# A change to a kernel

A Trainium2 kernel in raw Bass. Each change is traced through the code before it is run; then its result is given, and at the end why.

## The inputs

From the reference program:

~~~python
D_MODEL = 1024
BATCH = 1
SEQ = 512
DEPTH = 1
DEC_BATCH = 8
DEC_SEQ = 4
PAST_LEN = 256
PAGE_SIZE = 128
RET_HEADS = 4
RET_DK = 128
RET_DV = 128
RET_WIDTH = RET_HEADS * RET_DV
RET_CHUNK = 128
MOBA_HEADS = 8
MOBA_DH = 64
MOBA_WIDTH = MOBA_HEADS * MOBA_DH
MOBA_BLOCK = 256
MOBA_TOPK = 3
MOBA_QBLOCK = 128
N_GROUPS = 4
EXPERTS_PER_GROUP = 8
N_EXPERTS = N_GROUPS * EXPERTS_PER_GROUP
EXPERT_TOPK = 2
EXPERT_HIDDEN = 128
ALPHA = (2 * DEPTH) ** 0.25
BETA = (8 * DEPTH) ** -0.25
LN_EPS = 1e-5
W_IN = 4 * RET_WIDTH + 3 * MOBA_WIDTH + 2 * D_MODEL
kernel_name = "hybrid_retention_moba_hmoe_step"
F32 = jnp.float32
~~~

The reference program's inputs, by name, type and shape:

~~~text
x_prompt: float32 [1, 512, 1024]
x_sample: float32 [8, 4, 1024]
cache_k: float32 [1, 20, 128, 8, 64]
cache_v: float32 [1, 20, 128, 8, 64]
state_ret: float32 [1, 8, 4, 128, 128]
page_table: int32 [8, 2]
w_in: float32 [1, 1024, 5632]
b_merge: float32 [1, 2048]
gn_g: float32 [1, 512]
w_br_ret: float32 [1, 512, 1024]
w_br_moba: float32 [1, 512, 1024]
w_out: float32 [1, 1024, 1024]
ln1_g: float32 [1, 1024]
ln1_b: float32 [1, 1024]
w_router_group: float32 [1, 1024, 4]
b_router_group: float32 [1, 4]
w_router_expert: float32 [1, 4, 1024, 8]
b_router_expert: float32 [1, 4, 8]
w_exp_gate: float32 [1, 32, 1024, 128]
w_exp_up: float32 [1, 32, 1024, 128]
w_exp_down: float32 [1, 32, 128, 1024]
ln2_g: float32 [1, 1024]
ln2_b: float32 [1, 1024]
~~~

## The kernel

This version passes the check below. Parts that the changes do not touch are left out, as marked.

~~~python
from contextlib import ExitStack
import numpy as np
import concourse.bass as bass
from concourse import mybir
F32 = mybir.dt.float32
F32R = mybir.dt.float32r
I32 = mybir.dt.int32
U32 = mybir.dt.uint32
ALU = mybir.AluOpType
ACT = mybir.ActivationFunctionType
AX = mybir.AxisListType.X
P = 128
D = 1024
KD = D // P
NP, NS = 512, 32
T = NP + NS
HALF = T // 2
TT = NP // P + 1
SB, SL = 8, 4
# ... lines 20 to 23 left out
NE, NG, EPG = 32, 4, 8
CAP = 64
PAIRS = NE // 2
SLOTS = 12
OVT = (2 * T) // CAP + 1
OVP = (OVT + 1) // 2
COLS = PAIRS + OVP
EVEN = COLS + COLS % 2
EMPTY = 2048
ROW0 = 2 * NP + CAP + NS
# ... lines 34 to 41 left out
_CW = [("ident", P), ("dist", 512),
# ... lines 43 to 45 left out
       ("before", P), ("ones", P), ("iota", P), ("fold2", CAP), ("i4", NG), ("i8", EPG), ("e64", NE), ("tokid", 2 * TT), ("valid", TT), ("iv", OVT), ("eps", 1)]
# ... lines 47 to 52 left out
def constants():
# ... lines 54 to 61 left out
    put("iota", P, np.tile(p, (P, 1)))
# ... lines 63 to 65 left out
    ks = float(P) ** -0.5
# ... lines 67 to 79 left out
    s_of, h_of, q_of = p // NS, p % NS // SL, p % SL
    slope = np.array(SLOPES)[h_of]
    past = slope[:, None] * (np.arange(PAST)[None, :] - (PAST + q_of)[:, None])
    new = [np.where((j[None, :] // SL == 4 * g + s_of[:, None]) & (q_of[:, None] >= j[None, :] % SL),
# ... lines 84 to 86 left out
    put("fold", P, (s_of * SL + q_of)[:, None] == np.arange(4 * SL)[None, :])
    put("fold2", P, p[:, None] % CAP == np.arange(CAP)[None, :])
    put("i4", P, np.tile(np.arange(NG), (P, 1)))
    put("i8", P, np.tile(np.arange(EPG), (P, 1)))
    put("e64", P, np.tile(CAP * np.arange(NE), (P, 1)))
    tok = p[:, None] + P * np.arange(TT)[None, :]
    put("tokid", P, np.stack([np.where(tok < T, tok + c_ * T - EMPTY, 0) for c_ in range(2)], 1))
# ... lines 94 to 99 left out
        self.eng, self.sem, self.n = eng, sem, 0
# ... lines 101 to 108 left out
def hybrid_step(nc, xT_d, x_d, w_tiles, w_out_d, w_router, b_router, b_merge, gn_g, ln1_g, ln1_b, ln2_g, ln2_b,
# ... lines 110 to 112 left out
    with ExitStack() as ctx:
        def sb(name, shape, dt=F32):
            return ctx.enter_context(nc.sbuf_tensor(name, shape, dt))
        def sem(name):
            return ctx.enter_context(nc.semaphore(name))
# ... lines 118 to 137 left out
            return arena[0:rows, base:base + a * b].rearrange("p (a b) -> p a b", a=a)
        pt = tile3(OM, 2, 1280)
        tm = arena[:, TM:TM + 5 * 2560].rearrange("p (g t n) -> p g t n", g=5, t=TT)
        xT = tile3(XT, KD, T)
        fm = tile3(FM, 16, T)
        rk_t, rv_t, rg_t, mv_t = (tm[:, g] for g in (RK, RV, RG, MV))
        x_tm = tile3(0, TT, D)
        def expert(s):
            if s >= 8:
                return (cst[:, P:P + EW], scratch[:, 2048:2048 + EW],
                        w_ring[:, :, :].rearrange("p a n -> p (a n)")[:, 0:EW], arena[:, 0:EW])[s - 8]
            at = RING + (s + 5) % 8 * EW
            return arena[:, at:at + EW]
        xa_hi, xa_lo = under(0, [("xa_hi", [P, KD, T]), ("xa_lo", [P, KD, T])])
        oh_lo, oh_hi = under(0, [("slot_in_pair", [P, 2 * TT, P]), ("pair_of_slot", [P, 2 * TT, EVEN])])
        earlier, = under(6912, [("earlier", [P, 2 * P])])
        sel_t, = under(4096, [("selected", [P, TT, NE])])
        sel = sel_t[:]
        wo_late, m_hi = under(0, [("w_out_late", [P, 3, 2, D]), ("merged_hi", [P, 2, KD, P])])
        work = sb("work", [P, 2 * KD * T])
        def wo_part(k, lo):
            return wo_early[:, k, lo, :] if k < 5 else wo_late[:, k - 5, lo, :]
        def wo_raw(k):
            return arena[:, WO + (2 * k + 1) * D:WO + (2 * k + 2) * D] if k < 5 else work[:, (2 * k - 9) * D:(2 * k - 8) * D]
        merged = tile3(XT, KD, T)
        kv_s = tile3(XT, 4, 1024)
        rst = arena[:, XT + 4096:XT + 4352].rearrange("p (u v) -> p u v", u=2)
        xgT = work[:, 2048:4096].rearrange("p (u k t) -> p u k t", u=2, k=KD)
        yo = work[:, 4352:6400].rearrange("p (u n) -> p u n", u=2)
# ... lines 167 to 172 stand in the diff
        xg = [work[:, 0:1024], work[:, 1024:2048], w_ring[:, 3, :], work[:, 7168:8192]]
        w_hi2, w_lo2 = under(CO["cmask"][0], [("w_hi2", [P, D]), ("w_lo2", [P, D])])
        assert CO["cmask"][0] + 2 * D <= CO["sdecay"][0]
        cst = sb("cst", [P, NCONST])
        wr = sb("wr", [P, KD, NG + NE])
        br = sb("br", [P, NG + NE])
        bm = sb("bm", [P, 16])
        w_hi0, w_lo0 = under(3072, [("w_hi0", [P, D]), ("w_lo0", [P, D])])
        w_hi, w_lo = [w_hi0, w_hi1, w_hi2], [w_lo0, w_lo1, w_lo2]
        scratch = sb("scratch", [P, 5120])
        small = sb("small", [P, 2, 9])
        lg_m = scratch[:, 0:2560].rearrange("p (u n) -> p u n", u=2)
        sd = scratch[:, 2560:3584].rearrange("p (u n) -> p u n", u=2)
        past_st = cst[:, CO["room"][0]:CO["room"][0] + 6 * P].rearrange("p (u c v) -> p u c v", u=2, c=3)
        qbd = scratch[:, 3840:4864].rearrange("p (c q) -> p c q", c=4)
        qds = scratch[:, 4864:4992].rearrange("p (h q) -> p h q", h=RH)
        sds = scratch[:, 4992:5120].rearrange("p (h q) -> p h q", h=RH)
        st = tile3(TM, 16, P)
        om_s = arena[:, TM + 2048:TM + 2560]
        bt = w_ring[:, 2, :].rearrange("p (u n) -> p u n", u=2)
        vm = w_ring[:, 3, 0:512].rearrange("p (s v) -> p s v", s=4)
        qm = w_ring[:, 3, 512:1024].rearrange("p (s h q) -> p s h q", s=4, h=RH)
        spare = FM + 16 * T
        kd4, rv4, rg4, xs = (arena[:, spare + n * P:spare + (n + 1) * P] for n in range(4))
        pt_n = tile3(spare + 512, 3, P)
        oTs = tile3(spare + 896, 4, NS)
        lg_s = sb("lg_s", [P, NS + PAST])
        scaled_id = lg_s[:, 0:P]
        stack_s = lg_s[0:3 * NS, P:P + NS]
# ... lines 202 to 209 left out
        rtr = work[:, 4096:6400]
        logs = work[:, 6700:6700 + TT * 36].rearrange("p (t n) -> p t n", t=TT)
# ... lines 212 to 222 left out
        past_f, tok_f, sixty_f = (work[:, at:at + COLS] for at in (6656, 6688, 6720))
# ... lines 224 to 229 left out
        ps = ctx.enter_context(nc.psum_tensor("ps", [P, 8, 512], F32))
        def C(name, rows=P):
            o, w = CO[name]
            return cst[0:rows, o:o + w]
        ident = C("ident")
# ... lines 235 to 282 left out
        s_gsq = sem("group_std_ready")
        s_gn = sem("branch_rows_ready")
        s_ot = sem("branch_transposed")
        s_otc = sem("branch_copied")
        s_cgs = sem("gates_ready")
        s_cbu = sem("branches_used")
        s_mg = sem("merged_ready")
        s_wo = [sem(f"w_out_loaded{k}") for k in range(KD)]
        s_woh = sem("w_out_high_parts")
        s_wol = sem("w_out_low_parts")
        s_mh = sem("merged_high_parts")
        s_ml = sem("merged_low_parts")
        s_x = sem("x_rows_loaded")
        s_ln1 = sem("ln1_loaded")
        s_ln2 = sem("ln2_loaded")
        s_yh = sem("sample_y_half_done")
        s_xh = sem("sample_x1_half_ready")
        s_y = sem("y_done")
        s_yu = sem("y_used")
        s_var = sem("variance_ready")
        s_std = sem("std_ready")
        s_x1 = sem("x1_ready")
        s_x1s = sem("x1_stored")
        s_x1t = sem("x1_transposed")
        s_x1c = sem("x1_copied")
        s_lg = sem("router_logits_ready")
        s_gexp_i = sem("router_exp_in")
        s_gexp = sem("router_exp_done")
        s_tri = sem("rank_matrices_ready")
# ... lines 312 to 317 stand in the diff
        s_e = [sem(f"expert_gate_up_loaded{s}") for s in range(SLOTS)]
        s_ed = [sem(f"expert_down_loaded{s}") for s in range(SLOTS)]
        s_gx = [sem(f"tokens_gathered{u}") for u in range(4)]
        s_xt = sem("tokens_transposed")
        s_xc = sem("tokens_copied")
        s_gu = sem("gate_up_done")
        s_sl = sem("silu_done")
        s_h = sem("hidden_ready")
        s_ht = sem("hidden_transposed")
        s_hc = sem("hidden_copied")
        s_dn = sem("down_done")
        s_ye = sem("expert_rows_evacuated")
        s_ys = [sem(f"expert_rows_stored{u}") for u in range(2)]
        s_ovi = sem("overflow_index_ready")
        s_ovg = sem("overflow_gathered")
        s_ovw = sem("overflow_weights")
        s_ovs = sem("overflow_stored")
        s_ovd = sem("overflow_row_done")
        s_yl = sem("last_rows_evacuated")
        s_row = sem("slot_rows_ready")
        s_yg = [sem(f"rows_loaded{t}") for t in range(TT)]
        s_wt = sem("choice_weights_ready")
        s_wc = sem("choice_weights_stacked")
        s_dg = sem("weight_diagonals_ready")
        s_fz = sem("rows_summed")
        s_cen = sem("rows_centred")
        s_rs = sem("row_scales_ready")
        s_nrm = sem("rows_scaled")
        s_fin = sem("final_ready")
# ... lines 347 to 365 left out
        ORDER = ([("S", ("inner",))] + moba(0) + [("S", ("samp", 0))] + O("cross", 0) + inv(0) + skv(0)
                 + [("R", ("samp", 0))] + turned_head(0, 0) + ret(0) + turned_head(0, 1)
                 + moba(1) + O("pv", 0) + [("T", ("samp", 0))] + inv(1) + O("reto", 0) + O("sampv", 0) + ret(1)
                 + turned_head(1, 0) + O("reto", 1) + turned_head(1, 1) + O("sel", 0)
# ... lines 370 to 373 left out
                 + [("N", ("std",)), ("N", ("rows",)), ("V", (1,)), ("W", (1,))] + O("sel", 1) + [("G", (0,))]
# ... lines 375 to 417 left out
        def _(sp):
# ... lines 419 to 506 left out
                load_tile(m)
                if m == 12:
                    sp.wait_ge(s_otc, TT + 1)
                    sp.wait_ge(s_out, 32)
                if 12 <= m <= 20 and m % 2 == 0:
                    load_wo((m - 12) // 2)
            sp.wait_ge(s_tile, M_OF[("b", KD - 1)] + 1)
            for k in range(5, KD):
                load_wo(k)
            sp.wait_ge(s_tile, 3 * KD)
            sp.wait_ge(s_sto, 32)
            sp.dma_start(x_tm[:, 0:4, :], x_d[0:NP].rearrange("(t p) n -> p t n", p=P)).then_inc(s_x, 16)
            sp.dma_start(x_tm[0:NS, 4, :], x_d[NP:T]).then_inc(s_x, 16)
            sp.wait_ge(s_mg, 10)
            sp.dma_start(ln_g, ln1_g.partition_broadcast(P)).then_inc(s_ln1, 16)
            sp.dma_start(ln_b, ln1_b.partition_broadcast(P)).then_inc(s_ln1, 16)
            GU = 2 * D
            def load_parts(s, rows):
                sp.dma_start(expert(s)[:, 0:GU], rows[:, 0:GU]).then_inc(s_e[s], 16)
                sp.dma_start(expert(s)[:, GU:EW], rows[:, GU:EW]).then_inc(s_ed[s], 16)
            for s in range(3):
                load_parts(s, experts_d[s])
            for s in (10, 8, 9):
                load_parts(s, experts_d[s])
            for t in range(TT):
                if t == TT - 1:
                    sp.wait_ge(s_y, TT)
                    for s in range(3, 8):
                        load_parts(s, experts_d[s])
# ... lines 536 to 542 stand in the diff
            def next_experts(n):
                return [e + SLOTS for e in (2 * n, 2 * n + 1) if e + SLOTS < NE]
            def refill_down(n):
                sp.wait_ge(s_dn, n + 1)
                for e in next_experts(n):
                    sp.dma_start(expert(e % SLOTS)[:, GU:EW], experts_d[e][:, GU:EW]).then_inc(s_ed[e % SLOTS], 16)
            for n in range(11):
                sp.wait_ge(s_gu, n + 2)
                for e in next_experts(n):
                    sp.dma_start(expert(e % SLOTS)[:, 0:GU], experts_d[e][:, 0:GU]).then_inc(s_e[e % SLOTS], 16)
                if n > 0:
                    refill_down(n - 1)
            refill_down(10)
            sp.wait_ge(s_dn, 12)
            sp.dma_start(x_tm[:, 0:3], x1_d[0:3 * P].rearrange("(t p) n -> p t n", p=P)).then_inc(s_x, 16)
            sp.dma_start(ln_g, ln2_g.partition_broadcast(P)).then_inc(s_ln2, 16)
            sp.dma_start(ln_b, ln2_b.partition_broadcast(P)).then_inc(s_ln2, 16)
            sp.wait_ge(s_nov, 1)
            nov = sp.value_load(ev_i[0:1, 2 * OVP:2 * OVP + 1], min_val=0, max_val=OVP)
            with sp.If(nov > 0):
                with sp.Fori(0, nov) as i:
                    sp.wait_ge(s_dn, PAIRS + i)
                    for s in range(2):
                        e = sp.value_load(ev_i[0:1, bass.ds(2 * i + s, 1)], min_val=0, max_val=NE - 1)
                        sp.dma_start(expert(s), experts_d[bass.ds(e, 1)].rearrange("o p n -> (o p) n")
                                     ).then_inc(s_ovw, 16)
            for u in range(2):
                sp.wait_ge(s_ys[u], 16 * PAIRS // 2)
            sp.wait_ge(s_ovd, nov + 1)
            LAST = (4, 0, 1, 2, 3)
            for t in LAST:
                for g in range(2):
# ... lines 575 to 577 left out
                    else:
                        at = 2 * NP + g * CAP
                        sp.dma_start(x_tm[(g + 1) * NS:(g + 2) * NS, t, :], rows_d[at:at + NS]).then_inc(s_yg[t], 16)
            sp.wait_ge(s_fin, 1)
            sp.dma_start(y_sample.rearrange("b l n -> (b l) n"), x_tm[0:NS, 4, :]).then_inc(s_out, 16)
            for t in range(4):
# ... lines 584 to 587 left out
                sp.dma_start(y_prompt[0, t * P:(t + 1) * P, :], x_tm[:, t, :]).then_inc(s_out, 16)
# ... lines 589 to 594 left out
        def _(pe):
# ... lines 596 to 603 left out
            def project_split(b, bank, half, x_hi, x_lo, first=False):
                for k in range(KD):
                    if first and k % (KD // XQ) == 0:
# ... lines 607 to 612 left out
            def group(i, token_major):
                for j in range(4):
# ... lines 615 to 617 left out
                    project_split(j % 2, 2 * (j % 2), 0, xa_hi, xa_lo, first=j == 0 and token_major)
# ... lines 619 to 700 left out
            def products(jb):
# ... lines 702 to 750 left out
                else:
                    g = jb[1]
                    pe.wait_ge(s_ou, done("sampv", g))
                    for c in range(4):
                        m = mm(ps[:, b, c * 16:(c + 1) * 16], om_s[:, c * P:(c + 1) * P], C("fold"), start=True, stop=True)
# ... lines 756 to 768 left out
            def turn_rows(t):
# ... lines 770 to 774 left out
                else:
                    pe.wait_ge(s_ou, done("sel", 1))
# ... lines 777 to 833 left out
            def turn_x1(t):
                r = P if t < 4 else NS
                pe.wait_ge(*((s_x1, t + 1) if t < 4 else (s_xh, 1)))
                pe.wait_ge(s_x1c, t)
                for k in range(KD):
                    if t == 4 and k == 4:
                        pe.wait_ge(s_x1, t + 1)
                    m = tr(ps[:, 4 + k // 4, (k % 4) * P:(k % 4) * P + r], x_tm[0:r, t, k * P:(k + 1) * P], r)
                m.then_inc(s_x1t, 1)
            def router(t):
                r = P if t < 4 else NS
                pe.wait_ge(s_x1c, t + 1)
# ... lines 846 to 867 left out
                        mm(out, hi, wo_part(k, 1)[:, cols], start=False, stop=False)
                        m = mm(out, lo, wo_part(k, 0)[:, cols], start=False, stop=k == KD - 1)
                    if half == 0 and t > 1:
                        router(t - 2)
                m.then_inc(s_y, 1)
                if t == 1:
                    pe.wait_ge(s_cbu, 9)
                turn_x1(t - 1)
            router(TT - 2)
            turn_x1(TT - 1)
            router(TT - 1)
            pe.wait_ge(s_cbu, 9)
            def stay_active(n):
                for _ in range(n):
                    mm(ps[:, 3, 0:P], ident, ident, start=True, stop=True)
            stay_active(17)
            pe.wait_ge(s_msk, 1)
            pe.wait_ge(s_tri, 1)
            before, ones = earlier[:, 0:P], earlier[:, P:2 * P]
            rank_of = ps[:, 7, 0:(TT + 1) * NE].rearrange("p (t e) -> p t e", t=TT + 1)
            mm(rank_of[:, 0], before, sel[:, 0], start=True, stop=True)
            for s in range(TT):
                mm(rank_of[:, s + 1:TT + 1], ones, sel[:, s:s + 1].to_broadcast([P, TT - s, NE]),
                   start=s == 0, stop=False, skip_group_check=True)
            mm(rank_of[:, 1:TT], before, sel[:, 1:TT], start=False, stop=True, skip_group_check=True
               ).then_inc(s_pre, 1)
            pe.wait_ge(s_wt, 1)
            for g in range(2):
                for c in range(2):
                    mm(ps[c * CAP:(c + 1) * CAP, 5, g * TT:(g + 1) * TT], ident[:, g * CAP:(g + 1) * CAP], wts[:, c, :],
# ... lines 898 to 910 stand in the diff
                for k in range(KD):
                    m = tr(ps[:, k // 4, (k % 4) * P:(k % 4 + 1) * P], xg[u][:, k * P:(k + 1) * P], P)
                m.then_inc(s_xt, 1)
            def gate_up(slots, u, loaded):
                for s in range(2):
                    pe.wait_ge(*loaded(s))
                for k in range(KD):
                    for s in range(2):
                        m = mm(ps[s * CAP:(s + 1) * CAP, 2 + u, 0:2 * P], xgT[:, u, k, s * CAP:(s + 1) * CAP],
                               wgu(slots[s], k), start=k == 0, stop=k == KD - 1)
                m.then_inc(s_gu, 1)
            def turn_hidden(n, u):
                pe.wait_ge(s_h, n + 2)
                tr(ps[:, 2 + u, 2 * P:3 * P], hid[:, u], P).then_inc(s_ht, 1)
            def down(n, slots, u, loaded=True):
                pe.wait_ge(s_hc, n + 1)
                for s in range(2) if loaded else ():
                    pe.wait_ge(s_ed[slots[s]], 16 * ((2 * n + s) // SLOTS + 1))
                pe.wait_ge(s_ye, n + 1)
                for half in range(2):
                    for s in range(2):
# ... lines 932 to 945 stand in the diff
            down(PAIRS - 1, pair_slots(PAIRS - 1), 1)
            pe.wait_ge(s_nov, 1)
            nov = pe.value_load(ev_i[0:1, 2 * OVP:2 * OVP + 1], min_val=0, max_val=OVP)
            with pe.If(nov > 0):
                with pe.Fori(0, nov) as i:
                    pe.wait_ge(s_ovg, 16 * (i + 1))
                    pe.wait_ge(s_xc, PAIRS + 1 + i)
                    for k in range(KD):
                        m = tr(ps[:, k // 4, (k % 4) * P:(k % 4 + 1) * P], xg[0][:, k * P:(k + 1) * P], P)
                    m.then_inc(s_xt, 1)
                    pe.wait_ge(s_xc, PAIRS + 2 + i)
                    gate_up((0, 1), 0, lambda s: (s_ovw, 32 * (i + 1)))
                    turn_hidden(PAIRS + i, 0)
                    pe.wait_ge(s_ye, PAIRS + i + 2)
                    down(PAIRS + i, (0, 1), 0, loaded=False)
            pe.wait_ge(s_dg, 1)
            pe.wait_ge(s_yl, 1)
            pe.wait_ge(s_ye, PAIRS + nov + 2)
            pe.wait_ge(s_x, 48)
            def scaled_x1(t):
                for half in range(2):
                    mm(ps[:, 2 * t + half, :], scaled_id, x_tm[:, t, half * 512:(half + 1) * 512], start=True, stop=True,
                       skip_group_check=True)
            for t in range(3):
                scaled_x1(t)
            for _ in range(8):
                mm(ps[:, 7, 0:P], ident, ident, start=True, stop=True)
            for t in (4, 0, 1, 2, 3):
                if t == 2:
# ... lines 975 to 977 left out
                for half in range(2):
                    cols = slice(half * 512, (half + 1) * 512)
                    if t == 4:
                        m = mm(ps[0:NS, 6 + half, :], stack_s, x_tm[0:3 * NS, t, cols], start=True, stop=True)
                        continue
                    for g in range(2):
                        m = mm(ps[g * CAP:(g + 1) * CAP, 2 * t + half, :], dg[:, g, t], picked[:, t, g, cols],
# ... lines 985 to 987 left out
        def _(act):
# ... lines 989 to 1023 left out
            def biases(p):
# ... lines 1025 to 1028 left out
                for u in range(2):
                    m = A(bt[:, u], C("dist"), ACT.Identity, scale=SLOPES[2 * p + u])
# ... lines 1031 to 1072 left out
            for kind, jb in ORDER:
# ... lines 1074 to 1082 left out
                elif kind == "O" and jb == ("sel", 1):
                    act.wait_ge(s_ou, done("sel", 1))
                    act.wait_ge(s_qs, 1)
                    A(o_r[:, M_HI:M_HI + 4, NP:T], oTs, ACT.Identity).then_inc(s_otc, 1)
                elif (kind, jb) == ("N", ("std",)):
                    act.wait_ge(s_gst, 1)
                    A(gstd[:], gmv[:, :, 1], ACT.Sqrt, bias=C("eps")).then_inc(s_gsq, 1)
# ... lines 1090 to 1107 left out
            def merged_high(t, k0=0, k1=KD):
# ... lines 1109 to 1111 left out
                A(m_hi[:, t % 2, k0:k1, 0:r], merged[:, k0:k1, t * P:t * P + r], ACT.Identity).then_inc(s_mh, 1)
# ... lines 1113 to 1126 left out
            def std(n, r):
                act.wait_ge(s_var, n + 1)
                A(lsd[0:r, n:n + 1], lmv[0:r, n % 2, 1:2], ACT.Sqrt, bias=C("eps", r)).then_inc(s_std, 1)
            for t in range(TT):
# ... lines 1131 to 1139 left out
                m.then_inc(s_x1c, 1)
# ... lines 1141 to 1145 left out
            def copy_tokens(n, u):
                act.wait_ge(s_xt, n + 1)
# ... lines 1148 to 1166 left out
            act.wait_ge(s_dn, PAIRS)
            act.wait_ge(s_ys[1], 16 * (PAIRS // 2 - 1))
# ... lines 1169 to 1171 left out
            with act.If(nov > 0):
                with act.Fori(0, nov) as i:
                    copy_tokens(PAIRS + 1 + i, 0)
                    silu(PAIRS + i, 0)
                    copy_hidden(PAIRS + i, 0)
            for i, t in enumerate((4, 0, 1, 2, 3)):
                r = P if t < 4 else NS
                std(TT + i, r)
                if t != 3:
                    act.wait_ge(s_cen, i + 1)
                    act.wait_ge(s_rs, i + 1)
                    A(x_tm[0:r, t, :], x_tm[0:r, t, :], ACT.Identity, scale=lsd[0:r, TT + i:TT + i + 1]).then_inc(s_nrm, 1)
        @block.gpsimd
        def _(pool):
# ... lines 1186 to 1198 left out
            for h in range(RH):
                k = rk_t[:, 0:4, h * P:(h + 1) * P]
                pv.tensor_tensor(k, k, C("kdec").rearrange("p (h t) -> p h t", h=RH)[:, h, :].unsqueeze(2)
                                 .to_broadcast([P, 4, P]), ALU.mult)
                m = pv.tensor_scalar(rk_t[0:NS, 4, h * P:(h + 1) * P], rk_t[0:NS, 4, h * P:(h + 1) * P],
                                     C("kdec_s", NS)[:, h:h + 1], None, ALU.mult)
# ... lines 1205 to 1207 left out
            pv.tensor_tensor(rg_t[:, 0:4, :], rg_t[:, 0:4, :], gng.unsqueeze(1).to_broadcast([P, 4, G]), ALU.mult)
# ... lines 1209 to 1211 left out
            ch.link(pv.tensor_tensor(qds, fm[:, 4 * FM_OF[RQ]:4 * FM_OF[RQ] + 4, NP:T],
                                     C("qdec_s").rearrange("p (h q) -> p h q", h=RH), ALU.mult))
            for c in range(4):
                m = pv.tensor_tensor(qbd[:, c].rearrange("p (s h q) -> p s h q", s=SB, h=MH),
                                     fm[:, 4 * FM_OF[MQ] + c, NP:T].rearrange("p (s q) -> p s q", s=SB)
                                     .unsqueeze(2).to_broadcast([P, SB, MH, SL]),
                                     C("headmask").rearrange("p (c h) -> p c h", c=4)[:, c].unsqueeze(1).unsqueeze(3)
                                     .to_broadcast([P, SB, MH, SL]), ALU.mult)
            m.then_inc(s_qs, 1)
            def mask_samples(g):
                bcol = C("bcol").rearrange("p (b q) -> p b q", b=SB)
                for s in range(4):
                    m = pv.tensor_tensor(qm[:, s], qds, bcol[:, 4 * g + s:4 * g + s + 1, :].to_broadcast([P, RH, NS]),
                                         ALU.mult)
                m.then_inc(s_qm, 1)
                pv.tensor_tensor(vm, rv4.unsqueeze(1).to_broadcast([P, 4, P]),
                                 C("brow")[:, 4 * g:4 * g + 4].unsqueeze(2).to_broadcast([P, 4, P]), ALU.mult
                                 ).then_inc(s_vm, 1)
            pool.wait_ge(s_sp, 28)
            pool.wait_ge(s_mv, 16 * 12)
            mask_samples(0)
            pool.wait_ge(s_o, done("cross", 0))
            pool.wait_ge(s_s, used(("skv", 0, 3)))
            mask_samples(1)
            pool.wait_ge(s_x1s, 16 * TT)
            pool.wait_ge(s_idx, 1)
            def gather(dst, at, done):
                pv.indirect_dma_start(dst, None, x1_d, bass.IndirectOffsetOnAxis(at.bitcast(U32), 0),
                                      bounds_check=T - 1, oob_is_err=False).then_inc(done, 16)
            def scatter(at, src, done):
                pv.indirect_dma_start(rows_d, bass.IndirectOffsetOnAxis(at.bitcast(U32), 0), src, None,
                                      bounds_check=ROWS - 1, oob_is_err=False).then_inc(done, 16)
            def send_rows(n):
                pool.wait_ge(s_ye, n + 3)
# ... lines 1246 to 1253 stand in the diff
                    pool.wait_ge(s_row, 1)
                if n >= 6:
                    send_rows(n - 6)
            for n in range(PAIRS - 5, PAIRS):
                send_rows(n)
            pool.wait_ge(s_nov, 1)
            nov = pool.value_load(ev_i[0:1, 2 * OVP:2 * OVP + 1], min_val=0, max_val=OVP)
            with pool.If(nov > 0):
                with pool.Fori(0, nov) as i:
                    pool.wait_ge(s_xt, PAIRS + 1 + i)
                    pool.wait_ge(s_ovi, i + 1)
                    pool.wait_ge(s_idle, 2 * i + 1)
                    pool.wait_ge(s_ovd, i + 1)
                    pv.tensor_tensor(idle[:], C("eps"), C("eps"), ALU.add).then_inc(s_idle, 1)
                    gather(xg[0], idx_o[:], s_ovg)
                    pool.wait_ge(s_ye, PAIRS + i + 3)
                    pool.wait_ge(s_idle, 2 * i + 2)
                    pv.tensor_tensor(idle[:], C("eps"), C("eps"), ALU.add).then_inc(s_idle, 1)
                    scatter(row_o[:], yo[:, 0], s_ovs)
                    pool.wait_ge(s_ovs, 16 * (i + 1))
                    pool.wait_ge(s_idle, 2 * i + 3)
                    pv.tensor_tensor(idle[:], C("eps"), C("eps"), ALU.add).then_inc(s_ovd, 1)
            for i, t in enumerate((4, 0, 1, 2)):
                r = P if t < 4 else NS
                pool.wait_ge(s_nrm, i + 1)
                pv.tensor_tensor(x_tm[0:r, t, :], x_tm[0:r, t, :], ln_b[0:r], ALU.add).then_inc(s_fin, 1)
        @block.vector
        def _(dve):
            v = nc.vector
# ... lines 1283 to 1288 left out
            def split_weights(b, j, loaded, split_before, done):
# ... lines 1290 to 1292 left out
                v.tensor_tensor(w_lo[b][:], w_ring[:, j, :], w_hi[b][:].bitcast(F32), ALU.subtract).then_inc(done, 1)
            split_weights(0, 0, 16, 0, s_sp)
            for q in range(XQ):
# ... lines 1296 to 1298 left out
                v.tensor_tensor(xa_lo[:, k, :], xT[:, k, :], xa_hi[:, k, :].bitcast(F32), ALU.subtract
# ... lines 1300 to 1311 left out
            for n in range(20, 26):
                dve.wait_ge(s_proj, n + 1)
                split_weights(n % 2, (n + 2) % 4, 16 * ((n + 2) // 4 + 1), n + 2, s_sp)
                if n < 24:
# ... lines 1316 to 1319 left out
                    q, decay = fm[:, 4 * FM_OF[RQ] + h, :], C("qdec")[:, h * HALF:(h + 1) * HALF]
# ... lines 1321 to 1326 left out
            def scores(jb):
                bank = s_bank(jb)
                dve.wait_ge(s_s, used(jb))
                if jb[0] == "inner":
                    m = v.tensor_tensor(sds[0:NS], ps[0:NS, bank, 0:RH * NS].rearrange("p (h q) -> p h q", h=RH),
                                        C("sdecay", NS).rearrange("p (h q) -> p h q", h=RH), ALU.mult)
                elif jb[0] == "moba":
# ... lines 1334 to 1338 left out
                    m = v.tensor_tensor_reduce(logit(u, qb), ps[:, bank, 0:w], bt[:, u, 512 - w:512], -1.0, BIG,
                                               ALU.add, ALU.min, nmax[:, at:at + 1])
                elif jb[0] == "samp":
# ... lines 1342 to 1344 left out
                    m = v.tensor_tensor_reduce(lg_s[:], ps[:, bank, 0:NS + PAST], C("sbias")[:, NS * g:NS * g + NS + PAST],
                                               -1.0, BIG, ALU.add, ALU.min, nmax_s)
                elif jb[0] == "ret":
# ... lines 1348 to 1350 left out
                    m = v.tensor_tensor(sd[:, h % 2].rearrange("p (c n) -> p c n", c=4),
                                        ps[:, bank, :].rearrange("p (c n) -> p c n", c=4),
                                        C("cmask").rearrange("p (h n) -> p h n", h=RH)[:, h:h + 1, :]
                                        .to_broadcast([P, 4, P]), ALU.mult)
                else:
# ... lines 1356 to 1358 left out
                    m = v.scalar_tensor_tensor(s_, s_, float(GAMMAS[h] ** SL),
                                               ps[:, bank, :].rearrange("p (b v) -> p b v", b=4), ALU.mult, ALU.add)
# ... lines 1361 to 1372 left out
            def products(jb):
                bank = o_bank(jb)
                dve.wait_ge(s_o, O_IDX[jb] + 1)
                if jb[0] == "pv":
                    p = jb[1]
                    dve.wait_ge(s_ohm, p + 1)
                    m = v.tensor_tensor(o_r[:, M_LO + p, 0:NP], ps[:, bank, :], o_r[:, M_HI + p, 0:NP].bitcast(F32),
                                        ALU.subtract)
# ... lines 1381 to 1385 left out
                elif jb[0] == "rets":
# ... lines 1387 to 1392 left out
                    for c in range(1, 4):
                        m = v.scalar_tensor_tensor(state[:, c] if c < 3 else rst[:, h % 2], state[:, c - 1],
                                                   float(GAMMAS[h] ** P), ps[:, bank, c * P:(c + 1) * P],
                                                   ALU.mult, ALU.add)
                        if c < 3:
                            ch.link(m)
                elif jb[0] == "cross":
                    if jb[1] == 0:
                        m = v.tensor_copy(xs, ps[:, bank, 0:P])
                    else:
                        m = v.tensor_tensor(xs, xs, ps[:, bank, 0:P], ALU.add)
                elif jb[0] == "sampv":
                    if jb[1] > 0:
                        dve.wait_ge(s_o, done("sel", 0))
                    m = v.scalar_tensor_tensor(om_s.rearrange("p (h d) -> p h d", h=MH),
                                               ps[:, bank, :].rearrange("p (h d) -> p h d", h=MH), ssum_s,
                                               C("own").unsqueeze(2).to_broadcast([P, MH, DH]), ALU.mult, ALU.mult)
# ... lines 1410 to 1423 left out
            def norm_rows():
# ... lines 1425 to 1430 left out
                for h in range(RH):
                    o, n = rk_t[:, 3, h * P:(h + 1) * P], 4 * h + 3
                    m = v.tensor_scalar(o, o, gstd[:, n:n + 1], gmv[:, n, 0:1], ALU.mult, ALU.add)
# ... lines 1434 to 1439 left out
                ch.link(v.tensor_scalar(xs, xs, gmv[:, n, 0:1], gstd[:, n:n + 1], ALU.subtract, ALU.mult))
                v.tensor_tensor(xs, xs, rg4, ALU.mult).then_inc(s_gn, 1)
            def split_tile(m):
                if m < 2:
                    dve.wait_ge(s_hi, 28 + m + 1)
                    v.tensor_tensor(w_lo[w_buf(m)][:], w_ring[:, m % 4, :], w_hi[w_buf(m)][:].bitcast(F32), ALU.subtract
# ... lines 1446 to 1452 left out
            def turned_rows(t):
# ... lines 1454 to 1456 left out
                v.tensor_tensor(o_r[:, R_LO:R_LO + 4, cols], ps[:, x_bank(t), 0:4 * r].rearrange("p (c n) -> p c n", c=4),
                                o_r[:, R_HI:R_HI + 4, cols].bitcast(F32), ALU.subtract).then_inc(s_olo, 1)
# ... lines 1459 to 1473 left out
            v.tensor_tensor(o_r[:, M_LO:M_LO + 4, NP:T], oTs, o_r[:, M_HI:M_HI + 4, NP:T].bitcast(F32), ALU.subtract
                            ).then_inc(s_olo, 1)
            def merge(n):
# ... lines 1477 to 1485 left out
                v.tensor_tensor(mg, mg, tb, ALU.add).then_inc(s_mg, 1)
            def wo_low(k):
                dve.wait_ge(s_woh, k + 1)
                v.tensor_tensor(wo_part(k, 1), wo_raw(k), wo_part(k, 0).bitcast(F32), ALU.subtract).then_inc(s_wol, 1)
            def merged_low(t, n, k0=0, k1=KD):
                cols = slice(t * P, t * P + (P if t < 4 else NS))
                dve.wait_ge(s_mh, n)
                low = m_lo[:, k0:k1, cols] if t < 4 else m_hi[:, t % 2, :, NS:2 * NS]
                v.tensor_tensor(low, merged[:, k0:k1, cols],
                                m_hi[:, t % 2, k0:k1, 0:P if t < 4 else NS].bitcast(F32), ALU.subtract).then_inc(s_ml, 1)
# ... lines 1496 to 1518 left out
            for t in range(TT):
                r = P if t < 4 else NS
                z = x_tm[0:r, t, :]
                for q in range(2):
# ... lines 1523 to 1527 left out
                    m = v.scalar_tensor_tensor(z[:, cols], z[:, cols], ALPHA, ps[0:r, 2 * (t % 2) + q, :], ALU.mult, ALU.add)
                    if t == 4:
                        ch.link(m)
                        m = v.tensor_tensor(z[:, cols], z[:, cols], ps[NS:2 * NS, 2 * (t % 2) + q, :], ALU.add)
# ... lines 1532 to 1545 left out
                ch.link(v.scalar_tensor_tensor(z, z, lmv[0:r, t % 2, 0:1], ln_g[0:r], ALU.subtract, ALU.mult))
                inverse_std(t, r)
                if t == 4:
                    v.scalar_tensor_tensor(z[:, 0:512], z[:, 0:512], lsd[0:r, t:t + 1], ln_b[0:r, 0:512], ALU.mult, ALU.add
                                           ).then_inc(s_xh, 1)
                    v.scalar_tensor_tensor(z[:, 512:D], z[:, 512:D], lsd[0:r, t:t + 1], ln_b[0:r, 512:D], ALU.mult, ALU.add
                                           ).then_inc(s_x1, 1)
                else:
                    v.scalar_tensor_tensor(z, z, lsd[0:r, t:t + 1], ln_b[0:r], ALU.mult, ALU.add).then_inc(s_x1, 1)
            L = ch.link
            tt_, ts_, tr_ = v.tensor_tensor, v.tensor_scalar, v.tensor_reduce
            def tmp(o, *shape):
                n = int(np.prod(shape))
                a = rtr[:, o:o + n]
                if len(shape) == 2:
                    a = a.rearrange("p (a b) -> p a b", a=shape[0])
                elif len(shape) == 3:
                    a = a.rearrange("p (a b c) -> p a b c", a=shape[0], b=shape[1])
                return a
            s1, s2 = tmp(160, TT, NG, EPG), tmp(320, TT, NG, EPG)
            es4 = tmp(480, TT, NG, EPG)
            pos, ge = tmp(640, TT, NE), tmp(800, TT, NE)
            e5 = [tmp(960 + 40 * k, TT, EPG) for k in range(5)]
            g5 = [tmp(1160 + 20 * k, TT, NG) for k in range(4)]
            f5 = [tmp(1300 + 5 * k, TT) for k in range(12)]
            c32 = [tmp(1400 + 32 * k, NE) for k in range(5)]
            ev = tmp(1600, OVT, NE)
            evs = tmp(2250, 54)
            v.memset(tmp(1400, NE), 1.0)
# ... lines 1575 to 1578 left out
            tt_(logs[:, 0:4], lp[:, 0:4], br[:].unsqueeze(1).to_broadcast([P, 4, 36]), ALU.add)
            L(tt_(logs[0:NS, 4], lp[0:NS, 4], br[0:NS], ALU.add))
            def bc(a, n):
                return a.unsqueeze(2).to_broadcast([P, TT, n])
            def first_max(src, ramp, n, peak, eq, low, onehot):
                L(tr_(peak, src, AX, ALU.max))
                L(tt_(eq, src, bc(peak, n), ALU.is_ge))
                L(v.scalar_tensor_tensor(eq, eq, -64.0, C(ramp).unsqueeze(1).to_broadcast([P, TT, n]),
                                         ALU.mult, ALU.add))
                L(tr_(low, eq, AX, ALU.min))
                L(tt_(onehot, eq, bc(low, n), ALU.is_equal))
            gl = logs[:, :, 0:NG]
            el = logs[:, :, NG:NG + NE].rearrange("p t (g e) -> p t g e", g=NG)
            gmax, m1, m2, low, gsum, w1 = f5[0:6]
            first_max(gl, "i4", NG, gmax, g5[0], low, g5[1])
            tt_(dgl, gl, bc(gmax, NG), ALU.subtract).then_inc(s_gexp_i, 1)
            L(tt_(g5[2], g5[1], bc(C("valid"), NG), ALU.mult))
            L(tt_(es4, el, g5[1].unsqueeze(3).to_broadcast([P, TT, NG, EPG]), ALU.mult))
            es, es2, oh1, oh2, eq8 = e5
            L(tr_(es, es4.rearrange("p t g e -> p t e g"), AX, ALU.add))
            first_max(es, "i8", EPG, m1, eq8, low, oh1)
            L(v.scalar_tensor_tensor(es2, oh1, -BIG, es, ALU.mult, ALU.add))
            first_max(es2, "i8", EPG, m2, eq8, low, oh2)
            tt_(dm, m2, m1, ALU.subtract).then_inc(s_gexp_i, 1)
            for s_, oh in ((s1, oh1), (s2, oh2)):
                m = tt_(s_, oh.unsqueeze(2).to_broadcast([P, TT, NG, EPG]),
                        g5[2].unsqueeze(3).to_broadcast([P, TT, NG, EPG]), ALU.mult)
            L(m)
            flat = "p t g e -> p t (g e)"
            tt_(sel, s1.rearrange(flat), s2.rearrange(flat), ALU.add).then_inc(s_msk, 1)
            dve.wait_ge(s_gexp, 1)
            L(tr_(gsum, dgl, AX, ALU.add))
            dve.wait_ge(s_gexp, 2)
            L(ts_(w1, dm, 1.0, None, ALU.add))
            L(tt_(w1, w1, gsum, ALU.mult))
            L(v.reciprocal(wts[:, 0, :], w1))
# ... lines 1615 to 1622 stand in the diff
            L(tt_(over, tot.unsqueeze(2).to_broadcast([P, NE, more]),
                  C("e64")[:, 1:more + 1].unsqueeze(1).to_broadcast([P, NE, more]), ALU.is_gt))
            L(tr_(nov_, over, AX, ALU.add))
            tt_(pos, rank, C("e64").unsqueeze(1).to_broadcast(b32), ALU.add)
            L(v.tensor_tensor_scan(incl, one, nov_, 0.0, ALU.mult, ALU.add))
            L(v.scalar_tensor_tensor(off, incl, float(NE - 1), nov_, ALU.add, ALU.subtract))
            L(v.scalar_tensor_tensor(off, off, float(CAP), C("e64"), ALU.mult, ALU.subtract))
            L(v.scalar_tensor_tensor(ge, rank, float(CAP), off.unsqueeze(1).to_broadcast(b32), ALU.is_ge, ALU.mult))
            L(tt_(pos, pos, ge, ALU.add))
            both = tmp(160, 2, TT * NE)
            at = tmp(1600, 2, TT * NE)
            slf = tmp(1300, 2 * TT)
            L(tt_(at, pos.rearrange("p t e -> p (t e)").unsqueeze(1).to_broadcast([P, 2, TT * NE]), both, ALU.mult))
            L(tr_(slf, at.rearrange("p c (t e) -> p (c t) e", t=TT), AX, ALU.add))
            L(v.tensor_copy(slot_i[:].rearrange("p c t -> p (c t)"), slf))
            lo_i, hi_i = lohi[:, 0], lohi[:, 1]
            ts_(lo_i, slot_i[:], P - 1, None, ALU.bitwise_and)
            L(ts_(hi_i, slot_i[:], 7, None, ALU.logical_shift_right))
            lof, hif = tmp(2230, 2, TT), tmp(2240, 2, TT)
            eq_hi = work[:, 2048:2048 + 2 * TT * EVEN].rearrange("p (n q) -> p n q", n=2 * TT)
            v.tensor_copy(lof, lo_i)
            L(v.tensor_copy(hif, hi_i))
            for c in range(2):
                o = slice(c * TT, (c + 1) * TT)
                v.tensor_tensor(oh_lo[:, o], C("iota").unsqueeze(1).to_broadcast([P, TT, P]),
                                lof[:, c].unsqueeze(2).to_broadcast([P, TT, P]), ALU.is_equal)
                L(v.tensor_tensor(eq_hi[:, o], C("iota")[:, 0:EVEN].unsqueeze(1).to_broadcast([P, TT, EVEN]),
                                  hif[:, c].unsqueeze(2).to_broadcast([P, TT, EVEN]), ALU.is_equal))
                v.tensor_tensor(oh_hi[:, o], eq_hi[:, o],
                                C("tokid")[:, c * TT:(c + 1) * TT].unsqueeze(2).to_broadcast([P, TT, EVEN]),
# ... lines 1653 to 1655 left out
            ts_(row_f[:], held, float(EMPTY), None, ALU.add)
            L(ts_(past_f, held, float(T - EMPTY), float(T), ALU.is_ge, ALU.mult))
            L(tt_(tok_f, row_f[:], past_f, ALU.subtract))
            L(v.tensor_copy(idx_i[:], tok_f))
            ts_(idx_i[0:1], tok_f[0:1], float(T - 1), None, ALU.min).then_inc(s_idx, 1)
            ts_(past_f, held, float(T - EMPTY), float(CAP), ALU.is_ge, ALU.mult)
# ... lines 1662 to 1664 left out
            L(v.scalar_tensor_tensor(row_f[:], sixty_f, float(CAP), tok_f, ALU.mult, ALU.add))
            L(tt_(row_f[:], row_f[:], past_f, ALU.add))
            L(v.scalar_tensor_tensor(row_f[0:1], C("iota", 1)[:, 0:COLS], float(ROW0), row_f[0:1], ALU.add, ALU.min))
            v.tensor_copy(row_i[:], row_f[:]).then_inc(s_row, 1)
            i1 = incl[0:1]
            L(tt_(ev[0:1], i1.unsqueeze(1).to_broadcast([1, OVT, NE]),
                  C("iv", 1).unsqueeze(2).to_broadcast([1, OVT, NE]), ALU.is_le))
            L(tr_(evs[0:1, 0:OVT], ev[0:1], AX, ALU.add))
            L(v.memset(ev_i[:], 0))
            L(ts_(ev_i[0:1, 0:OVT], evs[0:1, 0:OVT], float(NE - 1), None, ALU.min))
            L(ts_(evs[0:1, 32:32 + OVP], C("iota", 1)[:, 0:OVP], 2.0, incl[0:1, NE - 1:NE], ALU.mult, ALU.is_lt))
            L(tr_(evs[0:1, 50:51], evs[0:1, 32:32 + OVP], AX, ALU.add))
# ... lines 1677 to 1684 left out
            tt_(dg, C("fold2").unsqueeze(1).unsqueeze(2).to_broadcast([P, 2, 4, CAP]),
                wcol[:, 0:2 * TT].rearrange("p (g t) -> p g t", g=2)[:, :, 0:4].unsqueeze(3).to_broadcast([P, 2, 4, CAP]),
# ... lines 1687 to 1709 left out
            expert_rows(PAIRS - 1, 1, lambda: dve.wait_ge(s_ys[1], 16 * (PAIRS // 2 - 1)), halves=1)
            dve.wait_ge(s_nov, 1)
            nov = dve.value_load(ev_i[0:1, 2 * OVP:2 * OVP + 1], min_val=0, max_val=OVP)
            with dve.If(nov > 0):
                with dve.Fori(0, nov) as i:
                    dve.wait_ge(s_ovd, i + 1)
                    v.tensor_copy(row_o[:], row_i[:, bass.ds(PAIRS + i, 1)])
                    v.tensor_copy(idx_o[:], idx_i[:, bass.ds(PAIRS + i, 1)]).then_inc(s_ovi, 1)
                    hidden(PAIRS + i, 0)
                    def free():
                        dve.wait_ge(s_ys[0], 16 * PAIRS // 2)
                        dve.wait_ge(s_ovd, i + 1)
                    expert_rows(PAIRS + i, 0, free)
# ... lines 1723 to 1730 left out
            def centre(i, t):
# ... lines 1732 to 1734 left out
                for q in range(2):
                    cols = slice(q * 512, (q + 1) * 512)
                    m = v.scalar_tensor_tensor(x_tm[0:r, t, cols], ps[0:r, b + q, :], lmv[0:r, n % 2, 0:1],
                                               ln_g[0:r, cols], ALU.subtract, ALU.mult)
# ... lines 1739 to 1747 left out
            z = x_tm[:, 3, :]
            v.scalar_tensor_tensor(z, z, lsd[:, 2 * TT - 1:2 * TT], ln_b, ALU.mult, ALU.add).then_inc(s_cen, 1)
def kernel(x_prompt, x_sample, cache_k, cache_v, state_ret, page_table, w_in, b_merge, gn_g, w_br_ret, w_br_moba,
# ... lines 1751 to 1761 left out
    at = dict(zip((RQ, RK, RV, RG, MQ, MK, MV), range(0, 7 * G, G)))
    order = [w[:, at[g]:at[g] + G] for g in (MK, RK, RV, RG, MV, RQ, MQ)] + [w[:, 7 * G:7 * G + D]]
    first = tiles(np.concatenate(order, 1))
# ... lines 1765 to 1772 left out
    arrays = {
        "xT": c(x.T.reshape(KD, P, T).transpose(1, 0, 2)),
        "x": c(x),
        "w_tiles": c(np.concatenate([first, both], 0)),
# ... lines 1777 to 1801 left out
~~~

## The check

Each version is built for the chip and then run in the instruction-level simulator with its race detector on. The run must end, and the outputs must be finite and agree with the reference within bounds. A version can fail by a data race, a semaphore race, a deadlock, NaN or inf, wrong values, a read of memory that it has not written, or a refusal by the build. The simulator fills memory that was never written with NaN and refuses most reads of bytes that still belong to an earlier tile.

## Change 1, to the kernel above

~~~diff
--- before.py
+++ after.py
@@ -167,6 +167,7 @@
         sg = work[:, 6400:6656].rearrange("p (u n) -> p u n", u=2)
         hid = work[:, 6656:6912].rearrange("p (u n) -> p u n", u=2)
         hidT = work[:, 6912:7168].rearrange("p (u n) -> p u n", u=2)
+        oh_first = work[:, 7168:7168 + TT * P].rearrange("p (t c) -> p t c", t=TT)
         picked = arena[:, RING:RING + 8 * D].rearrange("p (t g n) -> p t g n", t=4, g=2)
         dg = work[:, 8192:8704].rearrange("p (g t n) -> p g t n", g=2, t=4)
         w_ring = sb("w_ring", [P, 4, D])
@@ -312,6 +313,7 @@
         s_msk = sem("selection_ready")
         s_pre = sem("ranks_ready")
         s_oh = sem("slot_onehots_ready")
+        s_of = sem("first_pair_onehots_ready")
         s_ohu = sem("slot_onehots_used")
         s_idx = sem("slot_tokens_ready")
         s_nov = sem("overflow_count_ready")
@@ -536,7 +538,7 @@
                 sp.wait_ge(s_x1, t + 1)
                 rows = P if t < 4 else NS
                 sp.dma_start(x1_d[t * P:t * P + rows], x_tm[0:rows, t, :]).then_inc(s_x1s, 16)
-            sp.wait_ge(s_gx[0], 16)
+            sp.wait_ge(s_xt, 1)
             sp.wait_ge(s_x1t, TT)
             sp.wait_ge(s_x1s, 16 * TT)
             load_parts(11, experts_d[11])
@@ -898,13 +900,21 @@
                        start=True, stop=True, skip_group_check=True)
             mm(ps[NS:2 * NS, 5, 2 * TT:2 * TT + 1], ident[:, 0:NS], wts[:, 0, TT - 1:TT], start=True, stop=True,
                skip_group_check=True).then_inc(s_wc, 1)
-            stay_active(17)
+            def gather_first(k0, k1):
+                for k in range(k0, k1):
+                    for t in range(TT):
+                        r = P if t < 4 else NS
+                        m = mm(ps[:, k // 4, (k % 4) * P:(k % 4 + 1) * P], x_tm[0:r, t, k * P:(k + 1) * P],
+                               oh_first[0:r, t, :], start=t == 0, stop=t == TT - 1)
+                return m
+            pe.wait_ge(s_of, 1)
+            gather_first(0, 5)
             for n in range(2 * TT):
                 if n % TT == 0:
                     pe.wait_ge(s_oh, n // TT + 1)
                 m = mm(ps[:, 6, 256:256 + EVEN], oh_lo[:, n], oh_hi[:, n], start=n == 0, stop=n == 2 * TT - 1)
             m.then_inc(s_ohu, 1)
-            stay_active(15)
+            gather_first(5, KD).then_inc(s_xt, 1)
             def turn_tokens(n, u, par):
                 pe.wait_ge(s_gx[u], par)
                 pe.wait_ge(s_xc, n)
@@ -932,14 +942,11 @@
                         m = mm(ps[s * CAP:(s + 1) * CAP, 4 + 2 * u + half, :], hidT[:, u, s * CAP:(s + 1) * CAP],
                                wd(slots[s], half), start=True, stop=True)
                 m.then_inc(s_dn, 1)
-            pe.wait_ge(s_x1c, TT)
-            pe.wait_ge(s_idx, 1)
-            turn_tokens(0, 0, 16)
             for n in range(PAIRS):
                 u = n % 2
                 pe.wait_ge(s_xc, n + 1)
                 gate_up(pair_slots(n), u, lambda s: (s_e[pair_slots(n)[s]], 16 * ((2 * n + s) // SLOTS + 1)))
-                turn_tokens(n + 1, (n + 1) % 4, 16 * ((n + 1) // 4 + 1))
+                turn_tokens(n + 1, (n + 1) % 4, 16 * ((n + 1 + 3) // 4))
                 if n > 0:
                     down(n - 1, pair_slots(n - 1), 1 - u)
                 turn_hidden(n, u)
@@ -1246,8 +1253,8 @@
                 if n == PAIRS - 1:
                     pool.wait_ge(s_yl, 1)
                 scatter(row_i[:, n:n + 1], yo[:, n % 2], s_ys[n % 2])
-            for n in range(PAIRS + 1):
-                if n >= 4:
+            for n in range(1, PAIRS + 1):
+                if n >= 5:
                     pool.wait_ge(s_xt, n - 3)
                 gather(xg[n % 4], idx_i[:, n:n + 1], s_gx[n % 4])
                 if n == 5:
@@ -1615,8 +1622,14 @@
             tt_(wts[:, 1, :], wts[:, 0, :], dm, ALU.mult).then_inc(s_wt, 1)
             dve.wait_ge(s_pre, 1)
             one, nov_, incl, off, low_ = c32
+            first = tmp(2260, TT, 2)
             rank = ps[:, 7, 0:TT * NE].rearrange("p (t e) -> p t e", t=TT)
             tot = ps[:, 7, TT * NE:(TT + 1) * NE]
+            L(v.scalar_tensor_tensor(first, sel[:, :, 0:2], float(EMPTY), rank[:, :, 0:2], ALU.mult, ALU.add))
+            v.scalar_tensor_tensor(oh_first.rearrange("p t (e c) -> p t e c", e=2),
+                                   first.unsqueeze(3).to_broadcast([P, TT, 2, CAP]), float(EMPTY),
+                                   C("iota")[:, 0:CAP].unsqueeze(1).unsqueeze(1).to_broadcast([P, TT, 2, CAP]),
+                                   ALU.subtract, ALU.is_equal).then_inc(s_of, 1)
             more = T // CAP
             over = tmp(1600, NE, more)
             b32 = [P, TT, NE]
~~~

### Trace

1. Diff hunks in order:
   - A new view `oh_first` at work columns 7168 to 7808 (TT*P = 640).
   - A new semaphore `s_of`.
   - SP's wait before `load_parts(11, ...)` moves from `s_gx[0]` to `s_xt`.
   - PE drops two `stay_active` runs and gains `gather_first(0, 5)` before the slot one-hot matmuls and `gather_first(5, KD)` after them, writing PSUM banks 0 and 1. The second increments `s_xt`.
   - PE loses `turn_tokens(0, 0, 16)` and its two waits, and the `s_gx` thresholds change.
   - Pool gathers start at n = 1, and the `s_xt` wait starts at n = 5.
   - DVE gains `first` at rtr columns 2260 to 2270 and the write of `oh_first`.

2. Values of the one-hot. Selected: 2048 + rank - 2048 = rank. Unselected: rank - 2048, which is negative and never equals an iota value. Rank 64 or more matches nothing in 0..63. The layout `(e c)` puts expert 0 in slots 0 to 63 and expert 1 in 64 to 127, as `pos` = rank + 64e does. The matmul with `x_tm` stationary gives features by slots, the same layout as the transposes gave. Tile 4 uses 32 rows on both operands. Values hold; empty slots become zeros.

3. Is the new DVE operand set legal? `rank` is the only PSUM input of the first instruction; the second has SBUF inputs only and writes fp32 to SBUF. Its [P, 5, 2, 64] patterns have three free dims, though each folds to [10, 64]. `sel` is read without a bitcast, and its declared type is in the left-out `under`. No printed line refuses either form.

4. Does `first` clash with `evs = tmp(2250, 54)`? `evs` covers 2250 to 2304, so it does overlap in bytes. `evs` is first written after `s_row`, behind many linked DVE steps on the same engine, long after the one-hot has consumed `first`. Link waits close it.

5. Who used work 7168 to 7808 earlier? `merged_hi` starts at 6144 after `w_out_late` (3*2*1024) and runs to 8192 if `under(0)` begins at the start of `work`, as the equal size of xa_hi plus xa_lo suggests. PE reads it for y before the rank matmuls, and DVE writes `oh_first` after `s_pre`. `earlier` ends at 6912 + 256 = 7168, adjacent only.

6. PSUM banks 0 and 1. They last held y for tile 4, which DVE read before `s_x1` reached 5. That led through the router to `sel`, `s_pre` and `s_of`. Each k region is one closed group, t = 0 starting and t = 4 stopping, so a later start in the same bank disturbs no open sum. The Trainium skill's PSUM page says a first matmul clears bits, not data, so finished regions survive.

7. Semaphore counts. `s_xt` reaches 1 from `gather_first(5, KD)`; `turn_tokens(1)` makes it 2. `copy_tokens(0)` waits for 1. For `s_gx`: n+1 = 1 gives 16; 3 gives 16; 4 gives 16*(7//4) = 16, the first gather into xg[0]; 5 gives 32; 16 gives 64, after gathers 4, 8, 12 and 16. Pool n = 5 waits for `s_xt` 2, which is the read of xg[1]; n = 16 waits for 13. No cycle appears: `s_of` comes from DVE before it needs `s_ohu`.

8. Removed waits. `s_x1c` guarded ACT's reads of banks 4 and 5; the first `down` waits on `s_hc`, which ACT raises later in its own order. `s_idx` guarded DVE's read of bank 6; `down(1)` depends on DVE's later hidden step. SP's expert 11 goes over arena 0 to EW, which holds `x_tm`; `s_xt` at 1 follows the last read by `gather_first`, since matmuls complete in program order. That region is closed.

9. ACT's new earliest copy into `xgT` (work 2048 upward) meets `eq_hi` at 2048. PE passed `s_oh` 2 before raising `s_xt`, so DVE's use has ended.

10. Which gathers write over `oh_first`? `xg[3]` is `work[:, 7168:8192]`, whose first 640 columns are exactly `oh_first`. Pool's loop now runs:
   - n = 1 into xg[1], no `s_xt` wait.
   - n = 2 into `w_ring[:, 3, :]`, no wait.
   - n = 3 into xg[3], no wait, since `if n >= 5`.
   - n = 4 into xg[0], no wait.

   The only gates in front are `s_x1s` and `pool.wait_ge(s_idx, 1)`.

11. Is `s_idx` late enough to cover the one-hot's readers? DVE raises it after computing `idx_i` from `held`, the result of the bank 6 matmuls, whose completion is `m.then_inc(s_ohu, 1)`. The exact wait is in left-out lines. In PE order that increment follows `gather_first(0, 5)`, so those 25 matmuls are done. But `gather_first(5, KD).then_inc(s_xt, 1)` comes after it: 15 matmuls for k = 5, 6, 7, each reading `oh_first[0:r, t, :]`. `s_ohu` says nothing about them.

12. Could another edge cover it? The increment that marks their end is `s_xt` = 1. DVE's index chain has no printed wait on it, and Pool first waits on `s_xt` at n = 5, after gather 3 has been issued. SP's wait on `s_xt` stands before expert 11 and SP's later loads, none of which Pool waits for before gather 3. So after `s_ohu`, PE's reads of work 7168 to 7808 run beside a path DVE -> `s_idx` -> Pool -> DMA write of the same bytes, with no order between them. Gather 4 into xg[0] is different: its old contents, the slot one-hots, are finished at `s_ohu`.

13. Weighing: the values, counts and banks hold. The unordered pair is the indirect DMA into xg[3] against the last 15 first-pair matmuls, and it exists on every schedule as a missing edge, even where timing lets PE finish first. A build refusal over operand shape or type is a smaller possibility. The forecast is a data race on `oh_first`.

Verdict before the run: it fails with a data race (chance of passing: 6 in 100).

### Result

The version was refused by the build.

~~~text
AssertionError: scalar_tensor_tensor: in1 lowers to [[4450, 128], [0, 5], [0, 2], [1, 64]], which has 3 free dimensions of more than one element; the compiler back end takes at most two besides the partition dimension (contiguous dimensions merge: slice or rearrange the operand so that they do, or issue one scalar_tensor_tensor per outer index) (the compiler back end: "ScalarTensorTensor instruction requires 2D or 3D inputs")
  line 1812, in kernel: hybrid_step(nc, *args)
  line 1287, in hybrid_step: @block.vector
  line 1629, in _: v.scalar_tensor_tensor(oh_first.rearrange("p t (e c) -> p t e c", e=2),
~~~

## Trying a fix

The refusal is at line 1629, the `scalar_tensor_tensor` that change 1 adds for `oh_first`. Its in1, `C("iota")[:, 0:CAP]` unsqueezed twice and broadcast to [P, TT, 2, CAP], is printed as [0, 5], [0, 2], [1, 64] after the partition dimension: three free dimensions, where at most two are taken. Step 3 counted on a fold to [10, 64], which the build does not make for the two zero steps. A repair can supply one 10-long dimension. The output steps 128 and 64, and `first` steps 2 and 1, so both merge exactly; a single broadcast of iota does the rest in one instruction. Steps 10 to 12 hold a second fault: gather 3 writes `xg[3]` over `oh_first` while k = 5 to 7 still read it. Pool can wait for `s_xt` at 1 before that gather.

~~~diff
--- before.py
+++ after.py
@@ -1255,6 +1255,6 @@
                 scatter(row_i[:, n:n + 1], yo[:, n % 2], s_ys[n % 2])
             for n in range(1, PAIRS + 1):
-                if n >= 5:
-                    pool.wait_ge(s_xt, n - 3)
+                if n >= 3:
+                    pool.wait_ge(s_xt, max(n - 3, 1))
                 gather(xg[n % 4], idx_i[:, n:n + 1], s_gx[n % 4])
                 if n == 5:
@@ -1627,7 +1627,7 @@
             tot = ps[:, 7, TT * NE:(TT + 1) * NE]
             L(v.scalar_tensor_tensor(first, sel[:, :, 0:2], float(EMPTY), rank[:, :, 0:2], ALU.mult, ALU.add))
-            v.scalar_tensor_tensor(oh_first.rearrange("p t (e c) -> p t e c", e=2),
-                                   first.unsqueeze(3).to_broadcast([P, TT, 2, CAP]), float(EMPTY),
-                                   C("iota")[:, 0:CAP].unsqueeze(1).unsqueeze(1).to_broadcast([P, TT, 2, CAP]),
+            v.scalar_tensor_tensor(oh_first.rearrange("p t (e c) -> p (t e) c", e=2),
+                                   first.rearrange("p t e -> p (t e)").unsqueeze(2).to_broadcast([P, 2 * TT, CAP]), float(EMPTY),
+                                   C("iota")[:, 0:CAP].unsqueeze(1).to_broadcast([P, 2 * TT, CAP]),
                                    ALU.subtract, ALU.is_equal).then_inc(s_of, 1)
             more = T // CAP
~~~

All three tensor operands now have free dimensions of 10 and 64, with the same element order as before. Gathers 3 and 4 wait for `s_xt` 1, which PE raises after its last read of `oh_first` and without needing Pool, so no cycle forms; later thresholds stay the same. The remaining risk is a left-out user of the work columns or PSUM banks that the removed waits `s_x1c` and `s_idx` protected. That risk is moderate, so a pass is likelier than not. Chance of passing: 77 in 100.

The patched version passed the check.

The run confirms that the patched version builds and passes with both hunks together; it was not run on a chip, and neither hunk was tested alone. The operand hunk cures the refusal and keeps one instruction. The Pool wait gives up the overlap of gathers 3 and 4 with the last 15 matmuls. Moving `gather_first(5, KD)` ahead of the increment of `s_ohu` should order them as well, provided that PE still raises `s_xt` only after its wait for `s_oh` at 2, because step 9 rests on that order; this variant was not run.

## Why change 1 failed

The rule comes from the message: besides the partition dimension, an operand of `scalar_tensor_tensor` may keep at most two free dimensions of more than one element after contiguous ones merge. Before the change no such instruction stood here.

The second rule is that a gather may overwrite a buffer whose last reader is another engine only after a wait that covers that reader. `s_ohu` does not cover matmuls issued after it. Before the change, `stay_active` stood in their place and read only `ident`, so columns 7168 to 7808 had no such reader.

On a chip. The build refuses this version, so no program exists and nothing reaches a chip.

The trace in hindsight. Step 3 went wrong: "though each folds to [10, 64]". It assumed that the two zero-step dimensions of `in1` are folded in the check. The other printed `scalar_tensor_tensor` calls are written with at most two free dimensions, for example `C(ramp).unsqueeze(1).to_broadcast([P, TT, n])`; the printed broadcasts to four-dimensional shapes go to `tensor_tensor`. That was a reason to doubt the form, and the instruction's limit settles it.

Steps 10 to 13 name a second fault, which no run showed, since the refusal came first. It is inferred from the code, and it rests on left-out lines of the DVE block between the slot one-hots and `s_idx`, where a wait on `s_ohu` is presumed and none on `s_xt` is seen. The patched version closes it with Pool's wait for `s_xt` at 1 before gather 3. A build refusal comes before any race, so the ranking in step 13 was also wrong.

To carry over. For a new `scalar_tensor_tensor`, write each operand as step and count pairs and count the free dimensions larger than one that do not merge; more than two is refused, and stacked zero-step broadcasts should not be counted as one.
